# A change to a kernel

A Trainium2 kernel in Tile. Each change is traced through the code before it is run; then its result is given, and at the end why.

## The inputs

From the reference program:

~~~python
D_MODEL = 1024
BATCH = 1
SEQ = 1024
DEPTH = 1
CTX_LEN = 256
GRID_W = 64
CHUNK = 128
ROWS_PER_CHUNK = CHUNK // GRID_W
MIX_W = D_MODEL
S5_W = D_MODEL // 4
GM_W = MIX_W - S5_W
GM_HEAD_DIM = 128
GM_HEADS = GM_W // GM_HEAD_DIM
S5_GROUP = 16
S5_GROUPS = S5_W // S5_GROUP
S5_STATE = 64
IN_COLS = S5_W + 2 * GM_W
N_EXPERTS = 16
CAPACITY_FACTOR = 2
D_FF = 2816
ALPHA = (2.0 * DEPTH) ** 0.25
BETA = (8.0 * DEPTH) ** -0.25
LN_EPS = 1e-6
kernel_name = 'hybrid_gmlp_s5_ecmoe_prefix_dit_block'
_first_inputs = setup_inputs
_narrow_inputs = setup_inputs
~~~

The reference program's inputs, by name, type and shape:

~~~text
x: float32 [1, 1024, 1024]
c: float32 [1, 1024]
ctx: float32 [1, 256, 1024]
c_ctx: float32 [1024]
w_ada: float32 [1, 1024, 6144]
b_ada: float32 [1, 6144]
w_in: float32 [1, 1024, 1792]
gm_ws: float32 [1, 6, 128, 128]
gm_bs: float32 [1, 6, 128]
s5_a_re: float32 [1, 2, 16, 64]
s5_a_im: float32 [1, 2, 16, 64]
s5_log_step: float32 [1, 2, 16]
s5_b_re: float32 [1, 2, 16, 64, 16]
s5_b_im: float32 [1, 2, 16, 64, 16]
s5_c_re: float32 [1, 2, 16, 16, 64]
s5_c_im: float32 [1, 2, 16, 16, 64]
s5_d: float32 [1, 16, 16]
s5_w_glu: float32 [1, 256, 256]
s5_b_glu: float32 [1, 256]
w_out: float32 [1, 1024, 1024]
ln1_g: float32 [1, 1024]
ln1_b: float32 [1, 1024]
w_router: float32 [1, 1024, 16]
moe_w_gate: float32 [1, 16, 1024, 2816]
moe_w_up: float32 [1, 16, 1024, 2816]
moe_w_down: float32 [1, 16, 2816, 1024]
ln2_g: float32 [1, 1024]
ln2_b: float32 [1, 1024]
~~~

## The kernel

This version passes the check below.

~~~python
import math
from contextlib import ExitStack
import concourse.bass as bass
import concourse.tile as tile
from concourse import mybir
from concourse._compat import with_exitstack
F32 = mybir.dt.float32
F32R = mybir.dt.float32r
BF = mybir.dt.bfloat16
I32 = mybir.dt.int32
AF = mybir.ActivationFunctionType
OP = mybir.AluOpType
PSUM = bass.MemoryType.PSUM
D = 1024
SEQ = 1024
NT = SEQ // 128
E = 16
DFF = 2816
ALPHA = 2.0 ** 0.25
LN_EPS = 1e-6
MAGIC = 12582912.0
PI = math.pi
PPE = 33
RAW_A = 2
RAW_B = 6
HB = 4
AHEAD = 2
SMALL = [("ident", 128), ("combo", 130), ("before", 128), ("cc", 16), ("b_ada", 48), ("gm_bs", 6), ("b_glu", 2),
         ("w_router", 128), ("dcol", 16), ("tidx", 8), ("pidx", 1), ("slots", 128)]
def bc(ap, shape):
    return ap.to_broadcast(shape)
class S5:
    def __init__(self, nc, pool, psum, psum_tr, ident, par, dcol):
        self.nc, self.p, self.ps, self.ptr = nc, pool, psum, psum_tr
        self.ident, self.par, self.dcol = ident, par, dcol
    def t(self, name, *shape, tag=None, bufs=None):
        kw = {}
        if bufs:
            kw["bufs"] = bufs
        return self.p.tile([128, *shape], F32, name=name, tag=tag or name, **kw)
    def exp(self, out, x, w):
        nc, v = self.nc, self.nc.vector
        xc, n, r, p = w[:, 0], w[:, 1], w[:, 2], w[:, 3]
        v.tensor_scalar(xc, x, -88.0, 88.3, op0=OP.max, op1=OP.min)
        v.tensor_scalar(n, xc, 1.4426950408889634, MAGIC, op0=OP.mult, op1=OP.add)
        v.tensor_scalar(n, n, -MAGIC, None, op0=OP.add)
        v.scalar_tensor_tensor(r, n, -0.693359375, xc, op0=OP.mult, op1=OP.add)
        v.scalar_tensor_tensor(r, n, 2.12194440e-4, r, op0=OP.mult, op1=OP.add)
        v.tensor_scalar(p, r, 1.0 / 5040, None, op0=OP.mult)
        for k in (720, 120, 24, 6, 2, 1):
            v.scalar_tensor_tensor(p, p, 1.0 / k, r, op0=OP.add, op1=OP.mult)
        e = w[:, 4].bitcast(I32)
        v.tensor_scalar(e, n, 127.0, 8388608.0, op0=OP.add, op1=OP.mult)
        v.scalar_tensor_tensor(out, p, 1.0, w[:, 4], op0=OP.add, op1=OP.mult)
    def cmul(self, o, a, b, t):
        v = self.nc.vector
        v.tensor_tensor(t[0], a[0], b[0], OP.mult)
        v.tensor_tensor(t[1], a[1], b[1], OP.mult)
        v.tensor_tensor(t[2], a[0], b[1], OP.mult)
        v.tensor_tensor(t[3], a[1], b[0], OP.mult)
        v.tensor_tensor(o[0], t[0], t[1], OP.subtract)
        v.tensor_tensor(o[1], t[2], t[3], OP.add)
    def powers(self, out, base, n, t, sq):
        v = self.nc.vector
        v.memset(out[0][:, :, 0:1], 1.0)
        v.memset(out[1][:, :, 0:1], 0.0)
        v.tensor_copy(out[0][:, :, 1:2], base[0])
        v.tensor_copy(out[1][:, :, 1:2], base[1])
        k, i, cur = 2, 0, base
        while k < n:
            nxt = (sq[0][:, :, i:i + 1], sq[1][:, :, i:i + 1])
            self.cmul(nxt, cur, cur, [x[:, :, 0:1] for x in t])
            m = min(k, n - k)
            self.cmul([o[:, :, k:k + m] for o in out], [o[:, :, 0:m] for o in out],
                      [bc(x, [128, 16, m]) for x in nxt], [x[:, :, 0:m] for x in t])
            cur, k, i = nxt, k + m, i + 1
        return cur
    def flip(self, out, src, n, order):
        for c in range(2):
            o = out[c].rearrange("p (q d r) k -> p q d r k", q=4, d=2)
            s = src[c].rearrange("p (q d r) k -> p q d r k", q=4, d=2)
            for d in range(2):
                x = s[:, :, d, :, 0:n]
                self.nc.vector.tensor_copy(o[:, :, d], x if order[d] > 0 else x[:, :, :, ::-1])
    def params(self, small):
        nc, v = self.nc, self.nc.vector
        par = small.tile([128, 560], F32, name="s5par")
        nc.sync.dma_start(par, self.par[:, 0:560])
        pc = self.t("pc", 512)
        nc.sync.dma_start(pc, self.par[:, 560:1072])
        ar, ai, ls = par[:, 0:16], par[:, 16:32], par[:, 32:48]
        br = par[:, 48:304].rearrange("p (c h) -> p c h", h=16)
        bi = par[:, 304:560].rearrange("p (c h) -> p c h", h=16)
        self.cr = pc[:, 0:256].rearrange("p (c h) -> p c h", h=16)
        self.ci = pc[:, 256:512].rearrange("p (c h) -> p c h", h=16)
        w = small.tile([128, 24, 16], F32, name="s5w")
        step, rho, th, m = w[:, 5], w[:, 6], w[:, 7], w[:, 8]
        self.exp(step, ls, w)
        v.tensor_tensor(rho, ar, step, OP.mult)
        v.tensor_tensor(th, ai, step, OP.mult)
        self.exp(m, rho, w)
        n, r, a = w[:, 9], w[:, 10], w[:, 11]
        v.tensor_scalar(n, th, 1.0 / (2 * PI), MAGIC, op0=OP.mult, op1=OP.add)
        v.tensor_scalar(n, n, -MAGIC, None, op0=OP.add)
        c1 = 6.28125
        c2 = round((2 * PI - c1) * 2 ** 20) / 2.0 ** 20
        c3 = 2 * PI - c1 - c2
        v.scalar_tensor_tensor(r, n, -c1, th, op0=OP.mult, op1=OP.add)
        v.scalar_tensor_tensor(r, n, -c2, r, op0=OP.mult, op1=OP.add)
        v.scalar_tensor_tensor(r, n, -c3, r, op0=OP.mult, op1=OP.add)
        v.tensor_scalar(r, r, -3.1415925, 3.1415925, op0=OP.max, op1=OP.min)
        v.scalar_tensor_tensor(a, r, -1.0, r, op0=OP.mult, op1=OP.max)
        v.tensor_scalar(a, a, -1.0, PI / 2, op0=OP.mult, op1=OP.add)
        cs = (w[:, 12], w[:, 13])
        nc.scalar.activation(cs[1], r, AF.Sin)
        nc.scalar.activation(cs[0], a, AF.Sin)
        lam = (w[:, 14], w[:, 15])
        v.tensor_tensor(lam[0], m, cs[0], OP.mult)
        v.tensor_tensor(lam[1], m, cs[1], OP.mult)
        inv, x, y, lm = w[:, 16], w[:, 17], w[:, 18], w[:, 19]
        v.tensor_tensor(x, ar, ar, OP.mult)
        v.tensor_tensor(y, ai, ai, OP.mult)
        v.tensor_tensor(x, x, y, OP.add)
        v.reciprocal(inv, x)
        v.tensor_scalar(lm, lam[0], -1.0, None, op0=OP.add)
        fr, fi = w[:, 20], w[:, 21]
        v.tensor_tensor(x, lm, ar, OP.mult)
        v.tensor_tensor(y, lam[1], ai, OP.mult)
        v.tensor_tensor(x, x, y, OP.add)
        v.tensor_tensor(fr, x, inv, OP.mult)
        v.tensor_tensor(x, lam[1], ar, OP.mult)
        v.tensor_tensor(y, lm, ai, OP.mult)
        v.tensor_tensor(x, x, y, OP.subtract)
        v.tensor_tensor(fi, x, inv, OP.mult)
        self.bb = (self.t("bbr", 16, 16), self.t("bbi", 16, 16))
        self.bbn = self.t("bbn", 16, 16)
        t4 = [small.tile([128, 16, 16], F32, name=f"s5t{i}") for i in range(4)]
        self.cmul(self.bb, (bc(fr[:, :, None], [128, 16, 16]), bc(fi[:, :, None], [128, 16, 16])), (br, bi), t4)
        v.tensor_scalar(self.bbn, self.bb[1], -1.0, None, op0=OP.mult)
        self.r8 = self.t("r8", 16)
        v.tensor_tensor(x, m, m, OP.mult)
        v.tensor_tensor(x, x, x, OP.mult)
        v.tensor_tensor(self.r8, x, x, OP.mult)
        pw = [small.tile([128, 16, 16], F32, name=f"s5p{i}") for i in range(2)]
        sq = [small.tile([128, 16, 4], F32, name=f"s5q{i}") for i in range(2)]
        self.powers(pw, [x[:, :, None] for x in lam], 9, t4, sq)
        self.pa = [self.t(f"pa{i}", 16, 9) for i in range(2)]
        self.pb = [self.t(f"pb{i}", 16, 8) for i in range(2)]
        self.flip(self.pa, pw, 9, (1, -1))
        self.flip(self.pb, pw, 8, (-1, 1))
        t1 = [x[:, :, 0:1] for x in t4]
        ph = [w[:, 22][:, :, None], w[:, 23][:, :, None]]
        c0 = [x[:, :, None] for x in cs]
        self.cmul(ph, c0, c0, t1)
        self.cmul(c0, ph, ph, t1)
        self.cmul(ph, c0, c0, t1)
        v.tensor_tensor(x, w[:, 22], w[:, 22], OP.mult)
        v.tensor_tensor(y, w[:, 23], w[:, 23], OP.mult)
        v.tensor_tensor(x, x, y, OP.add)
        v.tensor_scalar(x, x, -0.5, 1.5, op0=OP.mult, op1=OP.add)
        for c in range(2):
            v.tensor_tensor(w[:, 22 + c], w[:, 22 + c], x, OP.mult)
        w8 = self.powers(pw, ph, 16, t4, sq)
        self.eb = [self.t(f"eb{i}", 16, 16) for i in range(2)]
        self.flip(self.eb, pw, 16, (1, -1))
        w16 = [x[:, :, 3:4] for x in sq]
        self.cmul(w16, w8, w8, t1)
        b16 = [w[:, 12 + c][:, :, None] for c in range(2)]
        for c in range(2):
            v.tensor_copy(b16[c], w16[c])
        self.powers(pw, b16, 10, t4, sq)
        self.ea = [self.t(f"ea{i}", 16, 10) for i in range(2)]
        self.flip(self.ea, pw, 10, (1, -1))
    def tmps(self, *shape):
        n = 1
        for s in shape:
            n *= s
        r = []
        for i in range(2):
            x = self.t(f"tmp{i}", 640, tag=f"tmp{i}")[:, 0:n]
            if len(shape) == 3:
                x = x.rearrange("p (a b c) -> p a b c", a=shape[0], b=shape[1])
            elif len(shape) == 2:
                x = x.rearrange("p (a b) -> p a b", a=shape[0])
            r.append(x)
        return r
    def cmul2(self, o, a, b, t, conj=False):
        v = self.nc.vector
        v.tensor_tensor(t[0], a[0], b[0], OP.mult)
        v.tensor_tensor(t[1], a[1], b[1], OP.mult)
        yield
        v.tensor_tensor(o[0], t[0], t[1], OP.add if conj else OP.subtract)
        v.tensor_tensor(t[0], a[0], b[1], OP.mult)
        yield
        v.tensor_tensor(t[1], a[1], b[0], OP.mult)
        v.tensor_tensor(o[1], t[0], t[1], OP.subtract if conj else OP.add)
        yield
    def lift_b(self, q):
        c = slice(4 * q, 4 * q + 4)
        sh = [128, 4, 8, 16]
        bl = [self.t(f"bl{i}", 4, 8, 16, tag=f"bp{i}") for i in range(2)]
        yield from self.cmul2(bl, [bc(x[:, c, :, None], sh) for x in self.pb], [bc(x[:, c, None, :], sh) for x in self.bb],
                   self.tmps(4, 8, 16))
        yield
        self.blT = [self.t(f"blT{i}", 4, 128) for i in range(2)]
        for i in range(2):
            ps = self.ptr()
            for k in range(4):
                self.nc.tensor.transpose(ps[:, k * 128:(k + 1) * 128], bl[i][:, k].rearrange("p j h -> p (j h)"),
                                         self.ident)
            self.nc.scalar.activation(self.blT[i].rearrange("p c x -> p (c x)"), ps, AF.Copy)
    def lift_c(self, q):
        c = slice(4 * q, 4 * q + 4)
        sh = [128, 4, 9, 16]
        self.cx = [self.t(f"cx{i}", 4, 9, 16) for i in range(2)]
        yield from self.cmul2(self.cx, [bc(x[:, c, :, None], sh) for x in self.pa],
                   [bc(x[:, c, None, :], sh) for x in (self.cr, self.ci)], self.tmps(4, 9, 16))
    def phasors(self, q):
        c = slice(4 * q, 4 * q + 4)
        sh = [128, 4, 10, 16]
        e = [self.t(f"e{i}", 4, 160) for i in range(2)]
        yield from self.cmul2([x.rearrange("p c (a b) -> p c a b", a=10) for x in e],
                   [bc(x[:, c, :, None], sh) for x in self.ea], [bc(x[:, c, None, :], sh) for x in self.eb],
                   self.tmps(4, 10, 16))
        self.e = e
    def toeplitz(self, q, dma):
        nc, v = self.nc, self.nc.vector
        yield
        t0 = self.t("t0", 2, 2, 15, 16)
        for gp in range(2):
            ps = self.ptr()
            rows = slice(gp * 64, gp * 64 + 64)
            for d in range(2):
                for r in range(2):
                    cc = d * 2 + r
                    for i, bb in enumerate((self.bb[0], self.bbn)):
                        nc.tensor.matmul(ps[0:16, cc * 128:(cc + 1) * 128], bb[rows, 4 * q + cc, :],
                                         self.cx[i][rows, cc, d:d + 8, :].rearrange("p b h -> p (b h)"),
                                         start=(i == 0), stop=(i == 1))
            x = ps.rearrange("p (d r b h) -> p d r b h", d=2, r=2, b=8)[0:16]
            o = t0[0:16, :, gp]
            nc.scalar.activation(o[:, :, 7:15, :], x[:, 0], AF.Copy)
            nc.scalar.activation(o[:, :, 0:7, :], x[:, 1, :, 0:7], AF.Copy)
            v.tensor_tensor(o[:, :, 7, :], o[:, :, 7, :], x[:, 1, :, 7], OP.add)
        yield
        t0 = t0.rearrange("p r g b h -> p (r g) b h")
        for g in range(4):
            v.scalar_tensor_tensor(t0[0:16, g, 7, :], self.ident[0:16, 0:16],
                                   self.dcol[0:16, 4 * q + g:4 * q + g + 1], t0[0:16, g, 7, :],
                                   op0=OP.mult, op1=OP.add)
        self.T = self.t("T", 4, 128)
        for j in range(8):
            dma(self.T[j * 16:(j + 1) * 16],
                t0[0:16].rearrange("p g b h -> p g (b h)")[:, :, (7 - j) * 16:(7 - j) * 16 + 128])
    def drive(self, q, u, mm):
        nc, v = self.nc, self.nc.vector
        self.z = [self.t(f"z{i}", 4, 160) for i in range(2)]
        for d in range(2):
            ps = []
            for i in range(2):
                p = mm()
                ps.append(p[:, 0:320].rearrange("p (r n) -> p r n", r=2))
                for r in range(2):
                    for gp in range(2):
                        rows = slice(gp * 64, gp * 64 + 64)
                        g = 4 * q + 2 * r + gp
                        w = self.blT[i][:, d * 2 + r, rows]
                        if d == 0:
                            nc.tensor.matmul(p[rows, r * 160:r * 160 + 160], w, u[:, g, :], start=True, stop=True)
                        else:
                            nc.tensor.matmul(p[rows, r * 160:r * 160 + 128], w, u[:, g, 32:160], start=True,
                                             stop=True)
                            nc.tensor.matmul(p[rows, r * 160 + 128:r * 160 + 160], w, u[:, g, 0:32], start=True,
                                             stop=True)
            c = slice(2 * d, 2 * d + 2)
            yield
            yield from self.cmul2([x[:, c] for x in self.z], [x[:, c] for x in self.e], ps, self.tmps(2, 160), conj=True)
    def scan(self, q):
        v = self.nc.vector
        for i in range(2):
            for c in range(4):
                z = self.z[i][:, c]
                if c >= 2:
                    z = z[:, ::-1]
                if c % 2 == 0:
                    yield
                v.tensor_tensor_scan(z, bc(self.r8[:, 4 * q + c:4 * q + c + 1], [128, 160]), z, 0.0, OP.mult, OP.add)
        self.P = [self.t(f"P{i}", 4, 128, tag=f"bp{i}") for i in range(2)]
        for d in range(2):
            c = slice(2 * d, 2 * d + 2)
            n = slice(31, 159) if d == 0 else slice(1, 129)
            er, ei = (x[:, c, n] for x in self.e)
            zr, zi = (x[:, c, n] for x in self.z)
            t = self.tmps(2, 128)
            yield
            v.tensor_tensor(t[0], er, zr, OP.mult)
            v.tensor_tensor(t[1], ei, zi, OP.mult)
            v.tensor_tensor(self.P[0][:, c], t[0], t[1], OP.subtract)
            yield
            v.tensor_tensor(t[0], er, zi, OP.mult)
            v.tensor_tensor(t[1], ei, zr, OP.mult)
            v.scalar_tensor_tensor(self.P[1][:, c], t[0], -1.0, t[1], op0=OP.mult, op1=OP.subtract)
    def read(self, q, u, mm):
        nc = self.nc
        out = []
        for gp in range(2):
            ps = mm()
            rows = slice(gp * 64, gp * 64 + 64)
            for r in range(2):
                g = 2 * r + gp
                o = ps[:, r * 128:(r + 1) * 128]
                nc.tensor.matmul(o, u[:, 4 * q + g, 32:160], self.T[:, g, :], start=True, stop=False)
                for d in range(2):
                    cc = d * 2 + r
                    for i in range(2):
                        nc.tensor.matmul(o, self.P[i][rows, cc, :],
                                         self.cx[i][rows, cc, 1 - d:9 - d, :].rearrange("p b h -> p (b h)"),
                                         start=False, stop=(d == 1 and i == 1))
            out.append(ps[:, 0:256].rearrange("p (r i h) -> p r i h", r=2, i=8))
        return out
@with_exitstack
def block_kernel(ctx: ExitStack, tc: tile.TileContext, a: dict, out: bass.AP):
    nc = tc.nc
    v, act, pe, pool = nc.vector, nc.scalar, nc.tensor, nc.gpsimd
    dram = ctx.enter_context(tc.tile_pool(name="dram", bufs=1, space=bass.MemoryType.DRAM))
    K = ctx.enter_context(tc.tile_pool(name="consts", bufs=1))
    RAW = ctx.enter_context(tc.tile_pool(name="raw", bufs=1))
    ps = ctx.enter_context(tc.tile_pool(name="psum", bufs=1, space=PSUM))
    ctx.enter_context(tc.manual_schedule())
    def mm():
        return ps.tile([128, 512], F32, name="mm", bufs=4)
    def trp():
        return ps.tile([128, 512], F32, name="tr", bufs=2)
    def acp():
        return ps.tile([128, 512], F32, name="ac", bufs=2)
    x_d = a["x"].rearrange("(t p) d -> t p d", p=128)
    mix_d = dram.tile([NT, 128, 768], F32, name="mix_d")
    n2_d = dram.tile([SEQ, D], F32, name="n2_d")
    acc_d = dram.tile([SEQ, D], F32, name="acc_d")
    src = [a["w_ada"][i] for i in range(8)] + [a["w_in"][i] for i in range(7)]
    src += [a["w_ada"][i] for i in range(8, 16)]
    src += [a["w_out"][i] for i in range(4)]
    src += [a["w_ada"][i] for i in range(16, 24)]
    n_pre = len(src)
    src += [a["w_moe"][i] for i in range(E * PPE)]
    raw = {}
    state = {"next": 0, "extra": None}
    def load_next():
        i = state["next"]
        if i >= len(src):
            return
        j = i - n_pre
        if i < 8:
            t = T_.tile([128, 2048], F32, name="rawa", bufs=8)
        elif state["extra"] is not None and j >= RAW_A and j % (RAW_A + RAW_B) >= RAW_A:
            t = state["extra"].tile([128, 2048], F32, name="rawx", bufs=RAW_B)
        else:
            t = RAW.tile([128, 2048], F32, name="raw", bufs=RAW_A)
        nc.sync.dma_start(t, src[i])
        raw[i] = t
        state["next"] = i + 1
    sp = K.tile([128, a["small"].shape[1]], F32, name="sp")
    nc.sync.dma_start(sp, a["small"])
    off = {}
    o = 0
    for name, w in SMALL:
        off[name] = sp[:, o:o + w]
        o += w
    ident, combo, before = off["ident"], off["combo"], off["before"]
    bcol = off["b_ada"].rearrange("p (c o) -> p c o", o=1)
    w_r = off["w_router"].rearrange("p (k e) -> p k e", e=E)
    mhalf = K.tile([128, 8], F32, name="mhalf")
    v.memset(mhalf, -0.5)
    def stats(x, st, mv, rstd):
        n = x.shape[1] // 512
        for i in range(n):
            v.bn_stats(st[:, i], x[:, i * 512:(i + 1) * 512])
        v.bn_aggr(mv, st)
        pool.tensor_scalar(rstd, mv[:, 1:2], LN_EPS, None, op0=OP.add)
        pool.tensor_tensor(rstd, rstd, mhalf[:, 0:1], OP.pow)
    def open_pool(name, side=None):
        c = tc.tile_pool(name=name, bufs=1, side=side) if side else tc.tile_pool(name=name, bufs=1)
        return c, c.__enter__()
    def close(c):
        c.__exit__(None, None, None)
    def row_stats(x):
        st = K.tile([128, 2, 6], F32, name="st", bufs=3)
        mv = K.tile([128, 2], F32, name="mv", bufs=3)
        rstd = K.tile([128, 1], F32, name="rstd", bufs=3)
        stats(x, st, mv, rstd)
        return mv, rstd
    pa, A_ = open_pool("s5", "right")
    pt, T_ = open_pool("ada")
    for _ in range(8):
        load_next()
    s_t = K.tile([128, 8, 32], F32, name="s_t")
    v.memset(s_t, 0.0)
    act.activation(s_t[:, :, 0:2], off["cc"].rearrange("p (k c) -> p k c", c=2), AF.Silu)
    s5 = S5(nc, A_, acp, trp, ident, a["s5par"], off["dcol"])
    psm, sm = open_pool("s5small", "right")
    s5.params(sm)
    close(psm)
    mod1 = K.tile([128, 16, 2], F32, name="mod1")
    mod2 = K.tile([128, 16], F32, name="mod2")
    def ada_piece(i, p):
        t = raw[i].rearrange("p (k n) -> p k n", k=8)
        for r in range(2):
            for c in range(4):
                k = 2 * c + r
                pe.matmul(p[32 * c:32 * c + 32], s_t[:, k, :], t[:, k, :], start=(r == 0), stop=(r == 1),
                          tile_position=(0, 32 * c))
    def ada_pair(i, pl):
        p = mm()
        ada_piece(i, p[:, 0:256])
        ada_piece(i + 1, p[:, 256:512])
        rows = pl.tile([128, 512], F32, name="arow", bufs=2)
        act.activation(rows, p, AF.Copy)
        return rows
    cols1 = acp()
    for i in range(0, 8, 2):
        rows = ada_pair(i, T_)
        for c in range(4):
            k = 2 * i + c
            pe.matmul(cols1[:, 2 * k:2 * k + 2], rows[:, c * 128:(c + 1) * 128], combo[:, 0:2], start=True, stop=True)
    c1 = cols1[:, 0:32].rearrange("p (c o) -> p c o", o=2)
    v.tensor_tensor(mod1, c1, bc(bcol[:, 0:16], [128, 16, 2]), OP.add)
    v.tensor_scalar(mod1[:, 8:16], mod1[:, 8:16], 1.0, None, op0=OP.add)
    close(pt)
    pw, W_ = open_pool("workA")
    p0, A0 = open_pool("phaseA")
    for _ in range(RAW_A):
        load_next()
    xmH = A0.tile([128, 8, SEQ], F32R, name="xmH")
    xmL = A0.tile([128, 8, SEQ], F32R, name="xmL")
    zk = A_.tile([128, 8, 256], F32, name="zk")
    U = A_.tile([128, 16, 160], F32, name="U")
    def conv_w(i):
        h = A0.tile([128, 8, 256], F32R, name="wh", bufs=2)
        l = A0.tile([128, 8, 256], F32R, name="wl", bufs=2)
        t = raw[i].rearrange("p (k n) -> p k n", k=8)
        act.activation(h, t, AF.Copy)
        v.tensor_tensor(l, t, h.bitcast(F32), OP.subtract)
        load_next()
        return h, l
    def prep(src_ap, mod, hi, lo):
        xt = W_.tile([128, D], F32, name="xt", bufs=2)
        nc.sync.dma_start(xt, src_ap)
        mv, rstd = row_stats(xt)
        v.tensor_scalar(xt, xt, mv[:, 0:1], rstd, op0=OP.subtract, op1=OP.mult)
        for half in range(2):
            p = trp()
            for c in range(4):
                k = 4 * half + c
                pe.transpose(p[:, c * 128:(c + 1) * 128], xt[:, k * 128:(k + 1) * 128], ident)
            t = W_.tile([128, 4, 128], F32, name="xmt", bufs=2)
            for c in range(4):
                k = 4 * half + c
                act.activation(t[:, c], p[:, c * 128:(c + 1) * 128], AF.Identity, scale=mod[:, 8 + k:9 + k],
                               bias=mod[:, k:k + 1])
            s = slice(4 * half, 4 * half + 4)
            act.activation(hi[:, s], t, AF.Copy)
            v.tensor_tensor(lo[:, s], t, hi[:, s].bitcast(F32), OP.subtract)
    def proj(p, xh, xl, w):
        for k in range(8):
            pe.matmul(p, xh[:, k], w[0][:, k], start=(k == 0), stop=False)
            pe.matmul(p, xh[:, k], w[1][:, k], start=False, stop=False)
            pe.matmul(p, xl[:, k], w[0][:, k], start=False, stop=(k == 7))
    wc = conv_w(8)
    zc = zk
    pend = []
    def z_s5(xh, xl, dst):
        p = mm()
        proj(p[:, 0:256], xh, xl, wc)
        z = W_.tile([128, 256], F32, name="zs5", bufs=2)
        act.activation(z, p[:, 0:256], AF.Copy)
        act.dma_start(dst, z)
    for t in range(2):
        s = slice((6 + t) * 128, (7 + t) * 128)
        ch, cl = xmH[:, :, s], xmL[:, :, s]
        prep(a["ctx"][t * 128:(t + 1) * 128], mod1[:, :, 1], ch, cl)
        z_s5(ch, cl, zc[t * 16:(t + 1) * 16])
    def by_group(q, n):
        t = W_.tile([128, 4, 8, 16], F32, name="zt", bufs=1)
        act.activation(t[0:n], zk.rearrange("p j (g h) -> p g j h", h=16)[0:n, 4 * q:4 * q + 4], AF.Copy)
        return t.rearrange("p g j h -> p g (j h)")
    p = trp()
    for q in range(4):
        t = by_group(q, 32)
        for g in range(4):
            c = 4 * q + g
            pe.transpose(p[:, c * 32:(c + 1) * 32], t[0:32, g], ident[0:32, 0:32])
    act.activation(U[:, :, 0:32], p.rearrange("p (g c) -> p g c", g=16), AF.Copy)
    for t in range(NT):
        s = slice(t * 128, (t + 1) * 128)
        prep(x_d[t], mod1[:, :, 0], xmH[:, :, s], xmL[:, :, s])
        z_s5(xmH[:, :, s], xmL[:, :, s], zk[t * 16:(t + 1) * 16])
    yk = []
    def s5_flow():
        for q in range(4):
            zt = by_group(q, 128)
            p = trp()
            for g in range(4):
                pe.transpose(p[:, g * 128:(g + 1) * 128], zt[:, g], ident)
            act.activation(U[:, 4 * q:4 * q + 4, 32:160], p.rearrange("p (g c) -> p g c", g=4), AF.Copy)
            yield
        yk.append(A_.tile([128, 8, 256], F32, name="yk", tag="zk"))
        for q in range(4):
            yield from s5.lift_b(q)
            yield from s5.lift_c(q)
            yield from s5.phasors(q)
            yield from s5.toeplitz(q, nc.sync.dma_start)
            yield from s5.drive(q, U, acp)
            yield from s5.scan(q)
            yield
            r = s5.read(q, U, acp)
            for gp in range(2):
                o = yk[0].rearrange("p i (g h) -> p g i h", g=16)[:, 4 * q + gp:4 * q + 4:2]
                act.activation(o, r[gp], AF.Gelu_apprx_tanh)
            yield
    flow = s5_flow()
    def pull(n):
        for _ in range(n):
            next(flow, None)
    ws = W_.tile([128, 6, 128], F32, name="ws")
    nc.sync.dma_start(ws, a["gm_ws"])
    live = {}
    def head_a(h, t):
        s = slice(t * 128, (t + 1) * 128)
        p = mm()
        proj(p[:, 0:256], xmH[:, :, s], xmL[:, :, s], wc)
        uv = W_.tile([128, 256], F32, name="uv", bufs=4)
        act.activation(uv, p[:, 0:256], AF.Gelu_apprx_tanh)
        st = W_.tile([128, 1, 6], F32, name="hst", bufs=4)
        mv = W_.tile([128, 2], F32, name="hmv", bufs=4)
        rstd = W_.tile([128, 1], F32, name="hrstd", bufs=4)
        v.bn_stats(st[:, 0], uv[:, 128:256])
        v.bn_aggr(mv, st)
        pool.tensor_scalar(rstd, mv[:, 1:2], LN_EPS, None, op0=OP.add)
        pool.tensor_tensor(rstd, rstd, mhalf[:, 0:1], OP.pow)
        v.tensor_scalar(uv[:, 128:256], uv[:, 128:256], mv[:, 0:1], rstd, op0=OP.subtract, op1=OP.mult)
        live[h, t] = uv
    def head_b(h, t):
        uv = live.pop((h, t))
        p = mm()
        pe.matmul(p[:, 0:128], ws[:, h, :], uv[:, 128:256], start=True, stop=True)
        m = W_.tile([128, 128], F32, name="mixu", bufs=4)
        v.scalar_tensor_tensor(m, p[:, 0:128], off["gm_bs"][:, h:h + 1], uv[:, 0:128], op0=OP.add, op1=OP.mult)
        nc.sync.dma_start(mix_d[t, :, h * 128:(h + 1) * 128], m)
    def ada_row(i, half, row, pl):
        rows = ada_pair(i, pl)
        load_next()
        load_next()
        p = trp()
        pe.matmul(p, combo[:, 2:130], rows, start=True, stop=True)
        s = slice(512 * half, 512 * half + 512)
        v.tensor_tensor(row[:, s], p, row[:, s], OP.add)
    def ada_cols(i, j, pl):
        rows = ada_pair(i, pl)
        load_next()
        load_next()
        p = trp()
        for c in range(4):
            pe.matmul(p[:, 2 * c:2 * c + 2], rows[:, c * 128:(c + 1) * 128], combo[:, 0:2], start=True, stop=True)
        v.tensor_tensor(mod2[:, j:j + 4, None], p[:, 0:8].rearrange("p (c o) -> p c o", o=2)[:, :, 0:1],
                        bcol[:, 24 + j:28 + j], OP.add)
        if j >= 8:
            v.tensor_scalar(mod2[:, j:j + 4], mod2[:, j:j + 4], 1.0, None, op0=OP.add)
    units = [(h, t) for h in range(6) for t in range(NT)]
    wn = conv_w(9)
    for i, (h, t) in enumerate(units):
        if t == 0:
            wc = wn
        if t == 3 and h + 1 < 6:
            wn = conv_w(10 + h)
        head_a(h, t)
        pull(3)
        if i >= 2:
            head_b(*units[i - 2])
    for u in units[-2:]:
        head_b(*u)
    close(p0)
    close(pw)
    pb1, B1 = open_pool("phaseB1")
    g1row = B1.tile([128, D], F32, name="g1row")
    nc.sync.dma_start(g1row, bc(a["b_ada"][0:1, 2048:3072], [128, D]))
    ada_row(15, 0, g1row, B1)
    ada_row(17, 1, g1row, B1)
    ada_cols(19, 0, B1)
    ada_cols(21, 4, B1)
    for _ in flow:
        pass
    wglu = B1.tile([128, 2, 256], F32, name="wglu")
    nc.sync.dma_start(wglu, a["w_glu"])
    gT = A_.tile([128, 2, SEQ], F32, name="gT", tag="U")
    for ch in range(2):
        for b in range(2):
            p = trp()
            for c in range(4):
                pe.transpose(p[:, c * 128:(c + 1) * 128], yk[0][:, 4 * b + c, ch * 128:(ch + 1) * 128], ident)
            o = gT[:, ch].rearrange("p (k i) -> p i k", i=8)[:, 4 * b:4 * b + 4]
            act.activation(o, p.rearrange("p (i k) -> p i k", i=4), AF.Copy)
    sH = B1.tile([128, 2, SEQ], F32R, name="sH", bufs=1)
    sL = B1.tile([128, 2, SEQ], F32R, name="sL", bufs=1)
    for b in range(2):
        for ch in range(2):
            p = mm()
            s = slice(512 * b, 512 * b + 512)
            for k in range(2):
                pe.matmul(p, wglu[:, k, ch * 128:(ch + 1) * 128], gT[:, k, s], start=(k == 0), stop=(k == 1))
            sg = B1.tile([128, 512], F32, name="sg", bufs=2)
            act.activation(sg, p, AF.Sigmoid, bias=off["b_glu"][:, ch:ch + 1], scale=1.0)
            v.tensor_tensor(sg, sg, gT[:, ch, s], OP.mult)
            act.activation(sH[:, ch, s], sg, AF.Copy)
            v.tensor_tensor(sL[:, ch, s], sg, sH[:, ch, s].bitcast(F32), OP.subtract)
    close(pa)
    pb2, B_ = open_pool("phaseB2")
    woH = B1.tile([128, 8, D], F32R, name="woH")
    woL = B1.tile([128, 8, D], F32R, name="woL")
    for i in range(4):
        t = raw[23 + i].rearrange("p (k n) -> p k n", k=2)
        s = slice(2 * i, 2 * i + 2)
        act.activation(woH[:, s], t, AF.Copy)
        v.tensor_tensor(woL[:, s], t, woH[:, s].bitcast(F32), OP.subtract)
        load_next()
    ada_cols(27, 8, B1)
    ada_cols(29, 12, B1)
    l1g = B_.tile([128, D], F32, name="l1g")
    l1b = B_.tile([128, D], F32, name="l1b")
    nc.sync.dma_start(l1g, bc(a["lnrows"][0:1], [128, D]))
    nc.sync.dma_start(l1b, bc(a["lnrows"][1:2], [128, D]))
    lg = K.tile([128, NT, E], F32, name="lg")
    loaded = {}
    def b_load(t):
        ml = B_.tile([128, 768], F32, name="ml", bufs=2)
        nc.sync.dma_start(ml, mix_d[t])
        xt = B_.tile([128, D], F32, name="xr", bufs=2)
        nc.sync.dma_start(xt, x_d[t])
        loaded[t] = ml, xt
    mixT = {}
    def b_tr(t):
        ml = loaded[t][0]
        mh = B_.tile([128, 6, 128], F32R, name="mh", bufs=2)
        mL = B_.tile([128, 6, 128], F32R, name="mL", bufs=2)
        for c0, n in ((0, 4), (4, 2)):
            p = trp()
            for c in range(n):
                pe.transpose(p[:, c * 128:(c + 1) * 128], ml[:, (c0 + c) * 128:(c0 + c + 1) * 128], ident)
            x = p[:, 0:n * 128].rearrange("p (c k) -> p c k", c=n)
            act.activation(mh[:, c0:c0 + n], x, AF.Copy)
            v.tensor_tensor(mL[:, c0:c0 + n], x, mh[:, c0:c0 + n].bitcast(F32), OP.subtract)
        mixT[t] = mh, mL
    def b_mm(t):
        xt = loaded[t][1]
        mh, mL = mixT[t]
        s = slice(t * 128, (t + 1) * 128)
        r = B_.tile([128, D], F32, name="r", bufs=2)
        for half in range(2):
            n = slice(512 * half, 512 * half + 512)
            p = mm()
            for k in range(8):
                xh, xl = (sH[:, k, s], sL[:, k, s]) if k < 2 else (mh[:, k - 2], mL[:, k - 2])
                pe.matmul(p, xh, woH[:, k, n], start=(k == 0), stop=False)
                pe.matmul(p, xh, woL[:, k, n], start=False, stop=False)
                pe.matmul(p, xl, woH[:, k, n], start=False, stop=(k == 7))
            v.tensor_tensor(r[:, n], p, g1row[:, n], OP.mult)
        v.scalar_tensor_tensor(r, xt, ALPHA, r, op0=OP.mult, op1=OP.add)
        mv, rstd = row_stats(r)
        v.scalar_tensor_tensor(r, r, mv[:, 0:1], l1g, op0=OP.subtract, op1=OP.mult)
        v.scalar_tensor_tensor(r, r, rstd, l1b, op0=OP.mult, op1=OP.add)
        st = B_.tile([128, D], F32, name="accst", bufs=1)
        act.activation(st, r, AF.Copy, scale=ALPHA)
        nc.sync.dma_start(acc_d[s], st)
        mv, rstd = row_stats(r)
        n2 = B_.tile([128, D], F32, name="n2", bufs=2)
        v.tensor_scalar(n2, r, mv[:, 0:1], rstd, op0=OP.subtract, op1=OP.mult)
        nc.sync.dma_start(n2_d[s], n2)
        mixT[t] = n2
    def b_route(t):
        n2 = mixT[t]
        hT = B_.tile([128, 8, 128], F32, name="hT", bufs=1)
        for half in range(2):
            p = trp()
            for c in range(4):
                k = 4 * half + c
                pe.transpose(p[:, c * 128:(c + 1) * 128], n2[:, k * 128:(k + 1) * 128], ident)
            for c in range(4):
                k = 4 * half + c
                act.activation(hT[:, k], p[:, c * 128:(c + 1) * 128], AF.Identity, scale=mod2[:, 8 + k:9 + k],
                               bias=mod2[:, k:k + 1])
        p = acp()
        for k in range(8):
            pe.matmul(p[:, 0:E], hT[:, k], w_r[:, k], start=(k == 0), stop=(k == 7))
        v.tensor_copy(lg[:, t], p[:, 0:E])
    b_load(0)
    b_load(1)
    b_tr(0)
    for t in range(NT):
        if t + 1 < NT:
            b_tr(t + 1)
        b_mm(t)
        if t + 2 < NT:
            b_load(t + 2)
        if t >= 1:
            b_route(t - 1)
    b_route(NT - 1)
    close(pb2)
    close(pb1)
    C_ = ctx.enter_context(tc.tile_pool(name="phaseC", bufs=1))
    g2row = C_.tile([128, D], F32, name="g2row")
    nc.sync.dma_start(g2row, bc(a["b_ada"][0:1, 5120:6144], [128, D]))
    ada_row(31, 0, g2row, C_)
    ada_row(33, 1, g2row, C_)
    state["extra"] = C_
    for _ in range(RAW_B):
        load_next()
    mx = C_.tile([128, NT, 1], F32, name="mx")
    aff = C_.tile([128, NT, E], F32, name="aff")
    v.tensor_reduce(mx[:, :, 0], lg, axis=mybir.AxisListType.X, op=OP.max)
    v.tensor_tensor(aff, lg, bc(mx, [128, NT, E]), OP.subtract)
    act.activation(aff, aff, AF.Exp)
    v.tensor_reduce(mx[:, :, 0], aff, axis=mybir.AxisListType.X, op=OP.add)
    v.reciprocal(mx, mx)
    v.tensor_tensor(aff, aff, bc(mx, [128, NT, E]), OP.mult)
    aux = C_.tile([128, NT, E, 5], BF, name="aux")
    res = C_.tile([128, NT, E], F32, name="res")
    tidx = off["tidx"].rearrange("p (t o) -> p t o", o=1)
    v.tensor_copy(aux[:, :, :, 0], bc(tidx, [128, NT, E]))
    v.tensor_copy(aux[:, :, :, 1], bc(off["pidx"][:, None, :], [128, NT, E]))
    v.tensor_copy(aux[:, :, :, 2], aff)
    v.tensor_tensor(res, aff, aux[:, :, :, 2], OP.subtract)
    v.tensor_copy(aux[:, :, :, 3], res)
    v.tensor_tensor(res, res, aux[:, :, :, 3], OP.subtract)
    v.tensor_copy(aux[:, :, :, 4], res)
    slots = off["slots"]
    ones1 = C_.tile([128, 1], BF, name="ones1")
    v.memset(ones1, 1.0)
    route = {}
    def route_flow(e):
        row = C_.tile([128, NT, 128], F32, name="affrow", bufs=1)
        for half in range(2):
            p = trp()
            for c in range(4):
                pe.transpose(p[:, c * 128:(c + 1) * 128],
                             aff[:, 4 * half + c, e:e + 1].to_broadcast([128, 128]), ident)
            act.activation(row[:, 4 * half:4 * half + 4], p.rearrange("p (c k) -> p c k", c=4), AF.Copy)
            yield
        rk = C_.tile([128, NT], F32, name="rk", bufs=1)
        for c in range(NT):
            gt = C_.tile([128, NT + 1, 128], BF, name="gt", bufs=2)
            s = aff[:, c, e:e + 1]
            v.tensor_scalar(gt[:, :c + 1], row[:, :c + 1], s, None, op0=OP.is_lt)
            if c + 1 < NT:
                v.tensor_scalar(gt[:, c + 1:NT], row[:, c + 1:], s, None, op0=OP.is_le)
            v.scalar_tensor_tensor(gt[:, NT], row[:, c], s, before, op0=OP.is_equal, op1=OP.mult)
            yield
            p = trp()
            for cc in range(NT):
                pe.matmul(p[:, cc:cc + 1], gt[:, cc], ones1, start=True, stop=(cc != c))
                if cc == c:
                    pe.matmul(p[:, c:c + 1], gt[:, NT], ones1, start=False, stop=True)
            if c == 0:
                v.tensor_copy(rk, p[:, 0:NT])
            else:
                v.tensor_tensor(rk, rk, p[:, 0:NT], OP.add)
        oh = C_.tile([128, NT, 128], BF, name="oh", bufs=1)
        for c in range(NT):
            v.tensor_scalar(oh[:, c], slots, rk[:, c:c + 1], None, op0=OP.is_equal)
        yield
        p = trp()
        for c in range(NT):
            pe.matmul(p[:, 0:5], oh[:, c], aux[:, c, e, :], start=(c == 0), stop=(c == NT - 1))
        ax = C_.tile([128, 8], F32, name="ax", bufs=2)
        v.tensor_copy(ax[:, 0:5], p[:, 0:5])
        idx = C_.tile([128, 1], I32, name="idx", bufs=2)
        v.scalar_tensor_tensor(idx, ax[:, 0:1], 128.0, ax[:, 1:2], op0=OP.mult, op1=OP.add)
        v.tensor_tensor(ax[:, 5:6], ax[:, 2:3], ax[:, 3:4], OP.add)
        v.tensor_tensor(ax[:, 6:7], ax[:, 5:6], ax[:, 4:5], OP.add)
        xg = C_.tile([128, D], F32, name="xg", bufs=1)
        pool.indirect_dma_start(out=xg, out_offset=None, in_=n2_d,
                                in_offset=bass.IndirectOffsetOnAxis(ap=idx[:, :1], axis=0))
        yield
        yield
        yield
        XH = C_.tile([128, 8, 128], F32R, name="XH", bufs=2)
        XL = C_.tile([128, 8, 128], F32R, name="XL", bufs=2)
        for half in range(2):
            p = trp()
            for c in range(4):
                k = 4 * half + c
                pe.transpose(p[:, c * 128:(c + 1) * 128], xg[:, k * 128:(k + 1) * 128], ident)
            t = C_.tile([128, 4, 128], F32, name="xgt", bufs=1)
            for c in range(4):
                k = 4 * half + c
                act.activation(t[:, c], p[:, c * 128:(c + 1) * 128], AF.Identity, scale=mod2[:, 8 + k:9 + k],
                               bias=mod2[:, k:k + 1])
            s = slice(4 * half, 4 * half + 4)
            act.activation(XH[:, s], t, AF.Copy)
            v.tensor_tensor(XL[:, s], t, XH[:, s].bitcast(F32), OP.subtract)
            yield
        route[e] = XH, XL, ax, idx
    seq = []
    for e in range(E):
        for n in range(6):
            g = n < 5
            b = n_pre + e * PPE + (n * 6)
            seq += [(e, n, "g", j, b + j) for j in range(2 if g else 1)]
            seq += [(e, n, "u", j, b + (2 if g else 1) + j) for j in range(2 if g else 1)]
            m = n - 1
            if n:
                seq += [(e, m, "d", j, n_pre + e * PPE + m * 6 + 4 + j) for j in range(2)]
        seq += [(e, 5, "d", 0, n_pre + e * PPE + 32)]
    conv = {}
    cpos = [0]
    def conv_next():
        if cpos[0] >= len(seq):
            return
        i = seq[cpos[0]][4]
        cpos[0] += 1
        h = C_.tile([128, 2048], F32R, name="eh", bufs=HB)
        l = C_.tile([128, 2048], F32R, name="el", bufs=HB)
        act.activation(h, raw[i], AF.Copy)
        v.tensor_tensor(l, raw[i], h.bitcast(F32), OP.subtract)
        conv[i] = h, l
        load_next()
    r0 = route_flow(0)
    for _ in r0:
        pass
    for _ in range(AHEAD):
        conv_next()
    nxt = None
    cur = {}
    n_scat = 0
    for (e, n, kind, j, i) in seq:
        XH, XL, ax, idx = route[e]
        if n == 0 and kind == "g" and j == 0:
            nxt = route_flow(e + 1) if e + 1 < E else iter(())
            cur["y"] = [acp(), acp()]
        conv_next()
        h, l = conv.pop(i)
        if kind in "gu":
            if j == 0:
                cur[kind] = mm()
            w = 512 if n < 5 else 256
            kk = 2048 // w
            hh = h.rearrange("p (k n) -> p k n", k=kk)
            ll = l.rearrange("p (k n) -> p k n", k=kk)
            p = cur[kind][:, 0:w]
            for c in range(kk):
                k = kk * j + c
                pe.matmul(p, XH[:, k], hh[:, c], start=(k == 0), stop=False)
                pe.matmul(p, XH[:, k], ll[:, c], start=False, stop=False)
                pe.matmul(p, XL[:, k], hh[:, c], start=False, stop=(k == 7))
            if k == 7 and kind == "g":
                hs = C_.tile([128, 512], F32, name="hs", bufs=2)
                act.activation(hs[:, 0:w], p, AF.Silu)
                cur["hs"] = hs
            elif k == 7:
                hs = cur["hs"]
                v.tensor_tensor(hs[:, 0:w], p, hs[:, 0:w], OP.mult)
                cur["hid", n] = hs
                if n == 5:
                    pass
        else:
            if j == 0:
                hs = cur.pop(("hid", n))
                nk = 4 if n < 5 else 2
                p = trp()
                for c in range(nk):
                    pe.transpose(p[:, c * 128:(c + 1) * 128], hs[:, c * 128:(c + 1) * 128], ident)
                tH = C_.tile([128, 512], F32R, name="tH", bufs=2)
                tL = C_.tile([128, 512], F32R, name="tL", bufs=2)
                act.activation(tH[:, 0:nk * 128], p[:, 0:nk * 128], AF.Copy)
                v.tensor_tensor(tL[:, 0:nk * 128], p[:, 0:nk * 128], tH[:, 0:nk * 128].bitcast(F32), OP.subtract)
                cur["t"] = tH, tL
            tH, tL = cur["t"]
            hh = h.rearrange("p (k n) -> p k n", k=2)
            ll = l.rearrange("p (k n) -> p k n", k=2)
            for c in range(2):
                k = 2 * j + c
                first = n == 0 and k == 0
                last = n == 5 and k == 1
                sl = slice(k * 128, (k + 1) * 128)
                for half in range(2):
                    y = cur["y"][half]
                    m = slice(512 * half, 512 * half + 512)
                    pe.matmul(y, tH[:, sl], hh[:, c, m], start=first, stop=False)
                    pe.matmul(y, tH[:, sl], ll[:, c, m], start=False, stop=False)
                    pe.matmul(y, tL[:, sl], hh[:, c, m], start=False, stop=last)
            if n == 5:
                yt = C_.tile([128, D], F32, name="yt", bufs=2)
                for half in range(2):
                    m = slice(512 * half, 512 * half + 512)
                    v.scalar_tensor_tensor(yt[:, m], cur["y"][half], ax[:, 6:7], g2row[:, m], op0=OP.mult,
                                           op1=OP.mult)
                pool.indirect_dma_start(out=acc_d, out_offset=bass.IndirectOffsetOnAxis(ap=idx[:, :1], axis=0),
                                        in_=yt, in_offset=None, compute_op=OP.add)
        next(nxt, None)
        if n == 5 and kind == "d":
            for _ in nxt:
                pass
    l2g = C_.tile([128, D], F32, name="l2g", tag="affrow")
    l2b = C_.tile([128, D], F32, name="l2b", tag="xg")
    nc.sync.dma_start(l2g, bc(a["lnrows"][2:3], [128, D]))
    nc.sync.dma_start(l2b, bc(a["lnrows"][3:4], [128, D]))
    out_t = out.rearrange("o (t p) d -> (o t) p d", p=128)
    acc_t = acc_d.rearrange("(t p) d -> t p d", p=128)
    for t in range(NT):
        r = C_.tile([128, D], F32, name="fin", tag="rawx", bufs=RAW_B)
        nc.sync.dma_start(r, acc_t[t])
        st = C_.tile([128, 2, 6], F32, name="fst", bufs=3)
        mv = C_.tile([128, 2], F32, name="fmv", bufs=3)
        rstd = C_.tile([128, 1], F32, name="frstd", bufs=3)
        stats(r, st, mv, rstd)
        v.scalar_tensor_tensor(r, r, mv[:, 0:1], l2g, op0=OP.subtract, op1=OP.mult)
        v.scalar_tensor_tensor(r, r, rstd, l2b, op0=OP.mult, op1=OP.add)
        nc.sync.dma_start(out_t[t], r)
def kernel(**inputs):
    import numpy as _np
    import concourse.bacc as _bacc
    import concourse.tile as _tile
    from concourse import mybir as _mybir
    from concourse.bass_utils import run_bass_kernel_spmd as _run
    g = {k: _np.asarray(x) for k, x in inputs.items()}
    f32 = _np.float32
    con = _np.ascontiguousarray
    def kp(w):
        return w.reshape(-1, 128, w.shape[1]).transpose(1, 0, 2)
    def split(w, n):
        p, k, m = w.shape
        return w.reshape(p, k, m // n, n).transpose(2, 0, 1, 3).reshape(m // n, p, k * n)
    arr = {}
    arr["x"] = g["x"][0]
    arr["ctx"] = g["ctx"][0]
    arr["w_ada"] = split(kp(g["w_ada"][0]), 256)
    arr["b_ada"] = g["b_ada"]
    w_in = kp(g["w_in"][0])
    u, vv = w_in[:, :, 256:1024], w_in[:, :, 1024:1792]
    chunks = [w_in[:, :, 0:256]]
    for h in range(6):
        s = slice(128 * h, 128 * h + 128)
        chunks.append(_np.concatenate([u[:, :, s], vv[:, :, s]], axis=2))
    arr["w_in"] = _np.stack([c.reshape(128, 2048) for c in chunks])
    arr["gm_ws"] = g["gm_ws"][0].transpose(2, 0, 1)
    arr["w_glu"] = kp(g["s5_w_glu"][0])
    arr["w_out"] = kp(g["w_out"][0]).reshape(128, 4, 2, D).transpose(1, 0, 2, 3).reshape(4, 128, 2048)
    arr["lnrows"] = _np.concatenate([g["ln1_g"], g["ln1_b"], g["ln2_g"], g["ln2_b"]], axis=0)
    def cols(m):
        m = m.reshape(2, 4, 2, 2, 64, *m.shape[3:])
        m = _np.moveaxis(m, (3, 4, 1, 0, 2), (0, 1, 2, 3, 4))
        return m.reshape(128, -1)
    ls = _np.broadcast_to(g["s5_log_step"][0][:, :, None], (2, 16, 64))
    arr["s5par"] = _np.concatenate(
        [cols(g["s5_a_re"][0]), cols(g["s5_a_im"][0]), cols(ls), cols(g["s5_b_re"][0]), cols(g["s5_b_im"][0]),
         cols(g["s5_c_re"][0].transpose(0, 1, 3, 2)), cols(g["s5_c_im"][0].transpose(0, 1, 3, 2))], axis=1)
    combo = _np.zeros((128, 130), f32)
    for r in range(4):
        combo[32 * r, 0] = 1.0
        combo[32 * r + 1, 1] = 1.0
        combo[32 * r, 2:] = 1.0
    dcol = _np.zeros((128, 16), f32)
    dcol[0:16] = g["s5_d"][0].T
    part = {
        "ident": _np.eye(128, dtype=f32),
        "combo": combo,
        "before": _np.triu(_np.ones((128, 128), f32), 1),
        "cc": _np.stack([g["c"][0].reshape(8, 128).T, g["c_ctx"].reshape(8, 128).T], axis=2).reshape(128, 16),
        "b_ada": g["b_ada"][0].reshape(48, 128).T,
        "gm_bs": g["gm_bs"][0].T,
        "b_glu": g["s5_b_glu"][0].reshape(2, 128).T,
        "w_router": kp(g["w_router"][0]).reshape(128, 128),
        "dcol": dcol,
        "tidx": _np.broadcast_to(_np.arange(8, dtype=f32), (128, 8)),
        "pidx": _np.arange(128, dtype=f32)[:, None],
        "slots": _np.broadcast_to(_np.arange(128, dtype=f32), (128, 128)),
    }
    arr["small"] = _np.concatenate([part[n] for n, w in SMALL], axis=1)
    moe = _np.empty((E, PPE, 128, 2048), f32)
    wg, wu, wd = g["moe_w_gate"][0], g["moe_w_up"][0], g["moe_w_down"][0]
    for e in range(E):
        kg, ku, kd = kp(wg[e]), kp(wu[e]), kp(wd[e])
        for n in range(6):
            s = slice(512 * n, min(512 * n + 512, DFF))
            b = 6 * n
            if n < 5:
                for j in range(2):
                    moe[e, b + j] = kg[:, 4 * j:4 * j + 4, s].reshape(128, 2048)
                    moe[e, b + 2 + j] = ku[:, 4 * j:4 * j + 4, s].reshape(128, 2048)
                    moe[e, b + 4 + j] = kd[:, 4 * n + 2 * j:4 * n + 2 * j + 2].reshape(128, 2048)
            else:
                moe[e, b] = kg[:, :, s].reshape(128, 2048)
                moe[e, b + 1] = ku[:, :, s].reshape(128, 2048)
                moe[e, b + 2] = kd[:, 20:22].reshape(128, 2048)
    arr["w_moe"] = moe.reshape(E * PPE, 128, 2048)
    nc = _bacc.Bacc("TRN2", target_bir_lowering=False, num_devices=1)
    arrays, args = {}, {}
    for name, x in arr.items():
        x = con(x)
        arrays[f"in_{name}"] = x
        args[name] = nc.dram_tensor(f"in_{name}", x.shape, _mybir.dt.from_np(x.dtype), kind="ExternalInput").ap()
    o = nc.dram_tensor("out_0", (1, SEQ, D), _mybir.dt.float32, kind="ExternalOutput").ap()
    with _tile.TileContext(nc) as tc:
        block_kernel(tc, args, o)
    r = _run(nc, [arrays], core_ids=[0])
    return r.results[0]["out_0"]
~~~

## The check

Each version is built for the chip and then run in the instruction-level simulator with its race detector on. The run must end, and the outputs must be finite and agree with the reference within bounds. A version can fail by a data race, a semaphore race, a deadlock, NaN or inf, wrong values, a read of memory that it has not written, or a refusal by the build. The simulator fills memory that was never written with NaN and refuses most reads of bytes that still belong to an earlier tile. Tile gives a tile its slot at its first write; tiles of one tag take their slots in the order in which the code first writes them, while other ready work may be reordered; a deadlock over slots is found when the kernel is built. The race detector takes semaphore waits and drains, with what follows from them, as order. Queue order serves between TensorE's matmuls and transposes, except in the row-tile case below; on another engine it does not order a compute instruction's write after an earlier compute instruction's read, whatever the distance. It also counts as data races, when nothing orders them, two engines on one PSUM bank and 32-partition quadrant, reads included; two matmuls from different row tiles of one tiling mode into one bank and quadrant; and two Pool instructions in which different Q7 cores both read or both write the same 16 partitions, the cores being counted from each operand's start partition. A wait on an engine's compute instruction covers its earlier compute instructions. Most reads of SBUF or PSUM bytes last written under another tensor's name are refused, padding included.

## Change 1, to the kernel above

~~~diff
--- before.py
+++ after.py
@@ -22,9 +22,9 @@
 PI = math.pi
 PPE = 33
 RAW_A = 2
-RAW_B = 6
-HB = 4
-AHEAD = 2
+RAW_B = 3
+HB = 6
+AHEAD = 4
 SMALL = [("ident", 128), ("combo", 130), ("before", 128), ("cc", 16), ("b_ada", 48), ("gm_bs", 6), ("b_glu", 2),
          ("w_router", 128), ("dcol", 16), ("tidx", 8), ("pidx", 1), ("slots", 128)]
 def bc(ap, shape):
@@ -342,7 +342,17 @@
     src += [a["w_out"][i] for i in range(4)]
     src += [a["w_ada"][i] for i in range(16, 24)]
     n_pre = len(src)
-    src += [a["w_moe"][i] for i in range(E * PPE)]
+    seq = []
+    for e in range(E):
+        for n in range(6):
+            g = 2 if n < 5 else 1
+            b = e * PPE + n * 6
+            seq += [(e, n, "g", j, b + j) for j in range(g)]
+            seq += [(e, n, "u", j, b + g + j) for j in range(g)]
+            if n:
+                seq += [(e, n - 1, "d", j, b - 2 + j) for j in range(2)]
+        seq += [(e, 5, "d", 0, e * PPE + 32)]
+    src += [a["w_moe"][s[4]] for s in seq]
     raw = {}
     state = {"next": 0, "extra": None}
     def load_next():
@@ -788,7 +798,7 @@
             for c in range(4):
                 k = 4 * half + c
                 pe.transpose(p[:, c * 128:(c + 1) * 128], xg[:, k * 128:(k + 1) * 128], ident)
-            t = C_.tile([128, 4, 128], F32, name="xgt", bufs=1)
+            t = C_.tile([128, 4, 128], F32, name="xgt", tag="arow", bufs=2)
             for c in range(4):
                 k = 4 * half + c
                 act.activation(t[:, c], p[:, c * 128:(c + 1) * 128], AF.Identity, scale=mod2[:, 8 + k:9 + k],
@@ -798,23 +808,12 @@
             v.tensor_tensor(XL[:, s], t, XH[:, s].bitcast(F32), OP.subtract)
             yield
         route[e] = XH, XL, ax, idx
-    seq = []
-    for e in range(E):
-        for n in range(6):
-            g = n < 5
-            b = n_pre + e * PPE + (n * 6)
-            seq += [(e, n, "g", j, b + j) for j in range(2 if g else 1)]
-            seq += [(e, n, "u", j, b + (2 if g else 1) + j) for j in range(2 if g else 1)]
-            m = n - 1
-            if n:
-                seq += [(e, m, "d", j, n_pre + e * PPE + m * 6 + 4 + j) for j in range(2)]
-        seq += [(e, 5, "d", 0, n_pre + e * PPE + 32)]
     conv = {}
     cpos = [0]
     def conv_next():
         if cpos[0] >= len(seq):
             return
-        i = seq[cpos[0]][4]
+        i = n_pre + cpos[0]
         cpos[0] += 1
         h = C_.tile([128, 2048], F32R, name="eh", bufs=HB)
         l = C_.tile([128, 2048], F32R, name="el", bufs=HB)
@@ -830,7 +829,8 @@
     nxt = None
     cur = {}
     n_scat = 0
-    for (e, n, kind, j, i) in seq:
+    for i, (e, n, kind, j, _) in enumerate(seq):
+        i += n_pre
         XH, XL, ax, idx = route[e]
         if n == 0 and kind == "g" and j == 0:
             nxt = route_flow(e + 1) if e + 1 < E else iter(())
@@ -887,7 +887,7 @@
                     pe.matmul(y, tH[:, sl], ll[:, c, m], start=False, stop=False)
                     pe.matmul(y, tL[:, sl], hh[:, c, m], start=False, stop=last)
             if n == 5:
-                yt = C_.tile([128, D], F32, name="yt", bufs=2)
+                yt = C_.tile([128, D], F32, name="yt", bufs=1)
                 for half in range(2):
                     m = slice(512 * half, 512 * half + 512)
                     v.scalar_tensor_tensor(yt[:, m], cur["y"][half], ax[:, 6:7], g2row[:, m], op0=OP.mult,
~~~

### Trace

1. Hunks in order.
- Constants: `RAW_B` 6→3, `HB` 4→6, `AHEAD` 2→4. They touch the tiles rawx, fin, eh and el, and the load distance.
- `seq` is now built beside `src`, and the expert weights are appended to `src` in `seq` order.
- `xgt` moves to tag `arow` with two slots.
- The old `seq` block is removed. `conv_next` takes `i = n_pre + cpos[0]`.
- The main loop enumerates `seq` and adds `n_pre`.
- `yt` has one slot instead of two.
- No PSUM tag changes: mm 4, tr 2 and ac 2 are still 8 banks.

2. Does the new `seq` name the right host chunks? `moe` is packed per expert as g,g,u,u,d,d at 6n, then 30, 31 and 32.
- n=0: b=0 gives g 0,1 and u 2,3.
- n=1: g 6,7, u 8,9, then "d" for n=0 at b-2+j = 4,5, which matches `moe[e, b + 4 + j]`.
- n=5: g=1, b=30 gives g 30, u 31, d of n=4 at 28,29, then d 32.
- Count per expert: 20+2+10+1 = 33 = `PPE`, so 528 in all. The last value is 15*33+32 = 527, inside `w_moe`.

3. Do keys agree? `src[n_pre + q]` is the chunk of `seq[q]`. `raw` is keyed by the global index, `conv_next` reads `raw[n_pre + cpos]`, and the loop pops `conv[i]` with `i = position + n_pre`. At position 8 (n=0, "d", j=0) all three use key 43, which holds chunk 4. The early names `e`, `n`, `g`, `b` are plain loop variables, rebound before later use. The nested functions that use such names bind their own. Nothing reassigns `seq`.

4. Load counter: n_pre = 8+7+8+4+8 = 35. Loads issued:
- 8 rawa, then 2, so next=10; seven `conv_w` calls give 17.
- Four ada calls in phase B1 give 25; four w_out conversions give 29; `ada_cols(27)` and `ada_cols(29)` give 33.
- `ada_row(31)` and `ada_row(33)` give 37.

So j=0,1 load while `extra` is None and use tag raw. Then three loads give j=2,3,4: j%5 is 2,3,4, hence rawx, three slots.

5. Could the shorter ring deadlock? `conv_next` for q converts first, then `load_next()` loads q+5.
- q=0 loads j=5: 5%5=0, tag raw, taking the slot of j=0, whose two readers (`act.activation(h, raw[i], ...)` and the `tensor_tensor` into `l`) are already issued.
- q=2 loads j=7: rawx, slot of j=2.
- Middle, q=100 loads 105, in the class and slot of 100.
- Last load, j=527, is issued by q=522; later calls return at `i >= len(src)`.

The old packing needed a wider window, since d chunks lay ahead of the next g and u. The new order makes consumption equal load order, so five slots suffice. Before conversion q, loads through q+4 exist, so no key is missing.

6. eh and el with six slots: four conversions precede the loop, and step p converts p+4, wanting the slot of p-2. The matmuls reading p-2 were emitted two steps earlier and need nothing later. At p=0 tiles 0..4 are live, in five slots. From p=524 on `conv_next` returns early, and `conv` still holds through 527. No cycle. The wait that guards reuse on ACT and DVE is the tile release, which depends on all the matmuls.

7. `xgt` on `arow`: in C_ that tag already exists through `ada_pair(..., C_)`, [128,512] F32 = 2048 B with bufs=2, and `[128, 4, 128]` F32 is also 2048 B.
- First writes: arow(31), arow(33), then xgt halves of expert 0, two slots alternating.
- arow(31) is read only by `pe.matmul(p, combo[:, 2:130], rows, ...)`, emitted before the routing, so its release does not depend on xgt.
- Stale bytes? Four activations write c=0..3, all 2048 B, before the `XH` copy and the `XL` subtract read them. No leftover byte is exposed.

8. `yt` with one slot: expert e's two `scalar_tensor_tensor` writes fill 1024 columns, then the accumulating scatter reads them. Expert e+1 must wait for that DMA's completion. The scatter waits for yt, idx and earlier accesses of `acc_d`, none of which follow yt(e+1). DVE waits on an older DMA, so there is no loop. The Trainium skill's DMA page warns that accumulates on shared bytes lose additions unless the earlier DMA's semaphore is awaited. Here both go through the tracked tile `acc_d`, and the single yt slot adds a wait between consecutive experts as well. Indices inside one scatter are the token rows at the distinct ranks 0..127 of one expert, unchanged.

9. "fin" shares rawx with `bufs=RAW_B`, now three. Eight r tiles of 4096 B sit in 8192 B slots. The load for t=3 needs the slot of t=0, whose store is earlier in the SP order. The first three wait for the last conversions of weights, already emitted. Each r is fully written by its load before `stats`.

10. Space in phase C, bytes per partition, tiles rounded up to 32.
- K: 2976+32+1024+192+96+96+128+64+512 = 5120. RAW: 16384.
- C_: g2row 4096, arow 4096, rawx 24576, mx/aff/aux/res/ones1 2368, affrow 4096, rk 32, gt 4608, oh 2048, ax and idx 128, xg 4096, XH and XL 16384, eh and el 98304, hs/tH/tL 12288, yt 4096, fst/fmv/frstd 384: 181600.
- Total 203104. The SBUF page of the Trainium skill puts usable space at about 208 KiB, leaving about 9,700. Growth against the old version is 32768-24576-2048-4096 = 2048. Phase A is unchanged by the diff and sums to about 208960, so phase C is not even the peak.

11. Operands: shapes, dtypes, engines and PSUM regions of every instruction are as before; only source DRAM rows and slots move. The matmul order into `cur["y"]` is still the same `seq`, with `first` at n=0,k=0 and `last` at n=5,k=1, so the sums are unchanged. Route tiles XH, ax and idx keep two slots and the same 16 yields inside 33 steps.

12. Weighing: no fault is found. The riskiest access is the reload of raw/rawx with distance 5, closed by `i = n_pre + cpos[0]` followed by `load_next()` after the conversion, in equal order. Next is single-slot `yt`, closed by its release on the scatter. The forecast is that the version builds, ends and matches the reference.

Verdict before the run: it passes the check (chance of passing: 93 in 100).

### Result

The version passed the check.

## Why change 1 passed

A near version deadlocked:

~~~text
DeadlockException: Deadlock detected!
Tile raw_5584 (needed by I-5585, InstDMACopy from kernel.py::359) is waiting for a slot of tag 'raw' (without tag= or offset=, a tile's tag is its name) of pool 'raw' (bufs=2); all of that tag's slots are held by raw_5431, raw_5457.
If the tiles on a line above must be live at the same time, raise bufs= for their tag or give some of them another tag.
  line 1001, in kernel: with _tile.TileContext(nc) as tc:
~~~

From that version to this one:

~~~diff
--- before.py
+++ after.py
@@ -343,5 +343,15 @@
     src += [a["w_ada"][i] for i in range(16, 24)]
     n_pre = len(src)
-    src += [a["w_moe"][i] for i in range(E * PPE)]
+    seq = []
+    for e in range(E):
+        for n in range(6):
+            g = 2 if n < 5 else 1
+            b = e * PPE + n * 6
+            seq += [(e, n, "g", j, b + j) for j in range(g)]
+            seq += [(e, n, "u", j, b + g + j) for j in range(g)]
+            if n:
+                seq += [(e, n - 1, "d", j, b - 2 + j) for j in range(2)]
+        seq += [(e, 5, "d", 0, e * PPE + 32)]
+    src += [a["w_moe"][s[4]] for s in seq]
     raw = {}
     state = {"next": 0, "extra": None}
@@ -799,15 +809,4 @@
             yield
         route[e] = XH, XL, ax, idx
-    seq = []
-    for e in range(E):
-        for n in range(6):
-            g = n < 5
-            b = n_pre + e * PPE + (n * 6)
-            seq += [(e, n, "g", j, b + j) for j in range(2 if g else 1)]
-            seq += [(e, n, "u", j, b + (2 if g else 1) + j) for j in range(2 if g else 1)]
-            m = n - 1
-            if n:
-                seq += [(e, m, "d", j, n_pre + e * PPE + m * 6 + 4 + j) for j in range(2)]
-        seq += [(e, 5, "d", 0, n_pre + e * PPE + 32)]
     conv = {}
     cpos = [0]
@@ -815,5 +814,5 @@
         if cpos[0] >= len(seq):
             return
-        i = seq[cpos[0]][4]
+        i = n_pre + cpos[0]
         cpos[0] += 1
         h = C_.tile([128, 2048], F32R, name="eh", bufs=HB)
@@ -831,5 +830,6 @@
     cur = {}
     n_scat = 0
-    for (e, n, kind, j, i) in seq:
+    for i, (e, n, kind, j, _) in enumerate(seq):
+        i += n_pre
         XH, XL, ax, idx = route[e]
         if n == 0 and kind == "g" and j == 0:
~~~

The easiest place to break is the expert weight ring: two `raw` slots and three `rawx` slots, chosen by `j % (RAW_A + RAW_B)`. Conversion q ends with `load_next()`, which loads q+5. That load is safe only if the tile whose slot it needs is converted before the new tile's own turn. `src += [a["w_moe"][s[4]] for s in seq]` with `i = n_pre + cpos[0]` makes load order equal conversion order, so load q+5 follows the last readers of tile q in the same class.

The near version differs only in these lines. It loaded chunks as packed, but converted expert 0 as ..., 12, 13, 14, 15, 10, 11. Chunks 10 and 11 are the down weights of n=1. Both have remainder 0 or 1 modulo 5, so they fill tag `raw`. Chunk 15 also needs `raw`, yet its conversion precedes theirs. ACT and DVE therefore wait for load 15, load 15 waits for a slot, and the slot waits for a later conversion on those engines.

The message says `raw_5584` waits while `raw_5431` and `raw_5457` hold both slots. These are likely chunks 15, 10 and 11; it prints no chunk numbers. The deciding rule, a tile waits while every slot of its tag is held, comes from the message. The order comes from the code.

The trace in hindsight. Step 5 decided it, with steps 2 to 4: load order equals conversion order, keys agree, and conversion q reloads q+5 in the same class. It said the old packing "needed a wider window" but did not work out the blocking chunk; the near run confirms that kind of failure. Recounted: 33 chunks per expert, 35 loads before them, 37 after `ada_row(33, 1, g2row, C_)`, 181600 bytes in `C_`, 203104 in phase C and 208960 in phase A. The pass settles the doubts on one `yt` slot, six `eh` and `el` slots, `xgt` on `arow` and three `fin` slots, as far as the simulator tests them. A run on a chip: not run.

To carry over. When a load ring is made smaller, list load order against conversion order per tag, and check that no load waits for a slot held by a tile converted only after the loaded one. Here making both orders the same closed it.
